# Expert MoE stage: two PSUM bank sets for gate/up, and the next expert's row transposes moved into the current expert's down projection; two semaphores dropped from the mixing stage

A Trainium2 kernel in raw Bass, reviewed for correctness before it was run.

## The reference

~~~python
import math
import jax, jax.numpy as jnp
from jax import lax
import numpy as np
D_MODEL = 1024
BATCH = 1
SEQ = 512
DEPTH = 1
DEC_BATCH = 1
DEC_SEQ = 2048
PAST_LEN = 128
GRID_W = 64
HEAD_DIM = 64
RWKV_WIDTH = 512
RWKV_HEADS = RWKV_WIDTH // HEAD_DIM
ATTN_WIDTH = D_MODEL - RWKV_WIDTH
ATTN_Q_HEADS = ATTN_WIDTH // HEAD_DIM
ATTN_KV_HEADS = 2
KV_WIDTH = ATTN_KV_HEADS * HEAD_DIM
W_LORA = 64
A_LORA = 64
G_LORA = 128
RWKV_COLS = 3 * RWKV_WIDTH + W_LORA + A_LORA + G_LORA
IN_COLS = RWKV_COLS + ATTN_WIDTH + 2 * KV_WIDTH
Q_BLOCK = 128
ROPE_THETA = 10000.0
ROPE_PAIRS = HEAD_DIM // 4
N_EXPERTS = 16
CAPACITY_FACTOR = 2
D_EXPERT = 1024
NORM_EPS = 1e-6
GN_EPS = 64e-5
kernel_name = "hymba_rwkv7_gqa_axial_ec_moe_encoder"
def rms_norm(x, gain, eps=NORM_EPS):
    xf = x.astype(jnp.float32)
    y = xf * lax.rsqrt(jnp.mean(xf * xf, axis=-1, keepdims=True) + eps)
    return (y * gain.astype(jnp.float32)).astype(x.dtype)
def axial_angles(n):
    rows = n // GRID_W
    row = jnp.repeat(jnp.arange(rows, dtype=jnp.float32), GRID_W)
    col = jnp.tile(jnp.arange(GRID_W, dtype=jnp.float32), rows)
    inv_freq = ROPE_THETA ** (-jnp.arange(ROPE_PAIRS, dtype=jnp.float32) / ROPE_PAIRS)
    return row[:, None] * inv_freq, col[:, None] * inv_freq
def rope_half(x, ang):
    cos = jnp.cos(ang)[None, :, None, :]
    sin = jnp.sin(ang)[None, :, None, :]
    x1, x2 = x[..., :ROPE_PAIRS], x[..., ROPE_PAIRS:]
    return jnp.concatenate([x1 * cos - x2 * sin, x2 * cos + x1 * sin], axis=-1)
def axial_rope(x, ang_row, ang_col):
    xf = x.astype(jnp.float32)
    half = HEAD_DIM // 2
    out = jnp.concatenate([rope_half(xf[..., :half], ang_row), rope_half(xf[..., half:], ang_col)], axis=-1)
    return out.astype(x.dtype)
def block_attention(q, k, v):
    b, n, hq, dh = q.shape
    hkv = k.shape[2]
    grp = hq // hkv
    nblk = n // Q_BLOCK
    qb = q.reshape(b, nblk, Q_BLOCK, hkv, grp, dh).transpose(1, 0, 2, 3, 4, 5)
    scale = 1.0 / math.sqrt(dh)
    def one_block(qi):
        s = jnp.einsum('bqkgd,bskd->bkgqs', qi, k).astype(jnp.float32) * scale
        p = jax.nn.softmax(s, axis=-1).astype(v.dtype)
        return jnp.einsum('bkgqs,bskd->bqkgd', p, v)
    out = lax.map(one_block, qb)
    return out.transpose(1, 0, 2, 3, 4, 5).reshape(b, n, hq * dh)
def centred_shift(x, taps):
    prev = jnp.pad(x[:, :-1], ((0, 0), (1, 0), (0, 0)))
    nxt = jnp.pad(x[:, 1:], ((0, 0), (0, 1), (0, 0)))
    return taps[0] * prev + taps[1] * x + taps[2] * nxt
def wkv7_scan(r, decay, k, v, kk_neg, kk_b, reverse):
    b, n, h, d = r.shape
    def step(state, inp):
        r_t, w_t, k_t, v_t, an_t, b_t = inp
        sa = jnp.einsum('bhij,bhj->bhi', state, an_t)
        state = (state * w_t[:, :, None, :] + sa[..., None] * b_t[:, :, None, :]
                 + v_t[..., None] * k_t[:, :, None, :])
        return state, jnp.einsum('bhij,bhj->bhi', state, r_t)
    s0 = jnp.zeros((b, h, d, d), jnp.float32)
    xs = tuple(jnp.swapaxes(t, 0, 1) for t in (r, decay, k, v, kk_neg, kk_b))
    _, ys = lax.scan(step, s0, xs, reverse=reverse)
    return jnp.swapaxes(ys, 0, 1)
def rwkv7_mix(feat, w0, w_lora_up, a0, a_lora_up, k_k, k_a, r_k, g_lora_up, ln_g, ln_b):
    f32 = jnp.float32
    b, n, _ = feat.shape
    feat = feat.astype(f32)
    splits = [RWKV_WIDTH, 2 * RWKV_WIDTH, 3 * RWKV_WIDTH,
              3 * RWKV_WIDTH + W_LORA, 3 * RWKV_WIDTH + W_LORA + A_LORA]
    r, k, v, wd, ad, gd = jnp.split(feat, splits, axis=-1)
    heads = lambda t: t.reshape(b, n, RWKV_HEADS, HEAD_DIM)
    kk = heads(k * k_k.astype(f32))
    kk = kk / jnp.maximum(jnp.linalg.norm(kk, axis=-1, keepdims=True), 1e-12)
    gate = jax.nn.sigmoid(gd) @ g_lora_up.astype(f32)
    tw = jnp.tanh(wd)
    y = jnp.zeros((b, n, RWKV_HEADS, HEAD_DIM), f32)
    k_bonus = jnp.zeros_like(k)
    for direction, reverse in ((0, False), (1, True)):
        w_log = -jax.nn.softplus(-(w0[direction].astype(f32) + tw @ w_lora_up[direction].astype(f32))) - 0.5
        decay = jnp.exp(-jnp.exp(w_log))
        a = jax.nn.sigmoid(a0[direction].astype(f32) + ad @ a_lora_up[direction].astype(f32))
        k_dir = k * (1.0 + (a - 1.0) * k_a.astype(f32))
        y = y + wkv7_scan(heads(r), heads(decay), heads(k_dir), heads(v), -kk, kk * heads(a), reverse)
        k_bonus = k_bonus + 0.5 * k_dir
    mu = jnp.mean(y, axis=-1, keepdims=True)
    var = jnp.mean(jnp.square(y - mu), axis=-1, keepdims=True)
    y = ((y - mu) * lax.rsqrt(var + GN_EPS)).reshape(b, n, RWKV_WIDTH) * ln_g.astype(f32) + ln_b.astype(f32)
    bonus = jnp.sum(heads(r) * heads(k_bonus) * r_k.astype(f32), axis=-1, keepdims=True) * heads(v)
    return (y + bonus.reshape(b, n, RWKV_WIDTH)) * gate
def expert_choice_moe(x, w_router, w_gate, w_up, w_down):
    b, n, d = x.shape
    num = b * n
    tokens = x.reshape(num, d)
    cap = CAPACITY_FACTOR * num // N_EXPERTS
    aff = jax.nn.softmax((tokens @ w_router).astype(jnp.float32), axis=-1)
    gates, idx = lax.top_k(aff.T, cap)
    xs = tokens[idx]
    hid = jax.nn.silu(jnp.einsum('ecd,edf->ecf', xs, w_gate)) * jnp.einsum('ecd,edf->ecf', xs, w_up)
    out = jnp.einsum('ecf,efd->ecd', hid, w_down) * gates[..., None].astype(x.dtype)
    y = jnp.zeros_like(tokens).at[idx.reshape(-1)].add(out.reshape(-1, d))
    return y.reshape(b, n, d)
def encoder_layer(x, norm1, w_in, shift_taps, w0, w_lora_up, a0, a_lora_up, k_k, k_a, r_k,
                  g_lora_up, ln_g, ln_b, q_norm, k_norm, w_out, norm2, w_router,
                  expert_w_gate, expert_w_up, expert_w_down):
    b, n, _ = x.shape
    proj = rms_norm(x, norm1) @ w_in
    rwkv_feat = centred_shift(proj[..., :RWKV_COLS], shift_taps)
    q, k, v = jnp.split(proj[..., RWKV_COLS:], [ATTN_WIDTH, ATTN_WIDTH + KV_WIDTH], axis=-1)
    ang_row, ang_col = axial_angles(n)
    q = axial_rope(rms_norm(q.reshape(b, n, ATTN_Q_HEADS, HEAD_DIM), q_norm), ang_row, ang_col)
    k = axial_rope(rms_norm(k.reshape(b, n, ATTN_KV_HEADS, HEAD_DIM), k_norm), ang_row, ang_col)
    v = v.reshape(b, n, ATTN_KV_HEADS, HEAD_DIM)
    attn_out = block_attention(q, k, v)
    rwkv_out = rwkv7_mix(rwkv_feat, w0, w_lora_up, a0, a_lora_up, k_k, k_a, r_k,
                         g_lora_up, ln_g, ln_b).astype(x.dtype)
    h = x + jnp.concatenate([rwkv_out, attn_out], axis=-1) @ w_out
    return h + expert_choice_moe(rms_norm(h, norm2), w_router, expert_w_gate, expert_w_up, expert_w_down)
def run_trunk(x, layer_params):
    for l in range(DEPTH):
        x = encoder_layer(x, *(p[l] for p in layer_params))
    return x
def setup_inputs(seed: int = 0) -> dict:
    key = jax.random.key(seed)
    ks = jax.random.split(key, 24)
    nrm = lambda i, shape: jax.random.normal(ks[i], shape, jnp.float32)
    base_taps = jnp.array([0.25, 0.5, 0.25], jnp.float32)[None, :, None]
    return {
        "x_prompt": nrm(0, (BATCH, SEQ, D_MODEL)),
        "x_sample": nrm(1, (DEC_BATCH, DEC_SEQ, D_MODEL)),
        "norm1": 1.0 + 0.1 * nrm(2, (DEPTH, D_MODEL)),
        "w_in": nrm(3, (DEPTH, D_MODEL, IN_COLS)) * D_MODEL ** -0.5,
        "shift_taps": base_taps + 0.05 * nrm(4, (DEPTH, 3, RWKV_COLS)),
        "w0": 0.5 * nrm(5, (DEPTH, 2, RWKV_WIDTH)),
        "w_lora_up": nrm(6, (DEPTH, 2, W_LORA, RWKV_WIDTH)) * 0.5 * W_LORA ** -0.5,
        "a0": 0.5 * nrm(7, (DEPTH, 2, RWKV_WIDTH)),
        "a_lora_up": nrm(8, (DEPTH, 2, A_LORA, RWKV_WIDTH)) * 0.5 * A_LORA ** -0.5,
        "k_k": 1.0 + 0.1 * nrm(9, (DEPTH, RWKV_WIDTH)),
        "k_a": 1.0 + 0.1 * nrm(10, (DEPTH, RWKV_WIDTH)),
        "r_k": 0.1 * nrm(11, (DEPTH, RWKV_HEADS, HEAD_DIM)),
        "g_lora_up": nrm(12, (DEPTH, G_LORA, RWKV_WIDTH)) * G_LORA ** -0.5,
        "ln_g": 1.0 + 0.1 * nrm(13, (DEPTH, RWKV_WIDTH)),
        "ln_b": 0.02 * nrm(14, (DEPTH, RWKV_WIDTH)),
        "q_norm": 1.0 + 0.1 * nrm(15, (DEPTH, HEAD_DIM)),
        "k_norm": 1.0 + 0.1 * nrm(16, (DEPTH, HEAD_DIM)),
        "w_out": nrm(17, (DEPTH, D_MODEL, D_MODEL)) * D_MODEL ** -0.5,
        "norm2": 1.0 + 0.1 * nrm(18, (DEPTH, D_MODEL)),
        "w_router": nrm(19, (DEPTH, D_MODEL, N_EXPERTS)) * D_MODEL ** -0.5,
        "expert_w_gate": nrm(20, (DEPTH, N_EXPERTS, D_MODEL, D_EXPERT)) * D_MODEL ** -0.5,
        "expert_w_up": nrm(21, (DEPTH, N_EXPERTS, D_MODEL, D_EXPERT)) * D_MODEL ** -0.5,
        "expert_w_down": nrm(22, (DEPTH, N_EXPERTS, D_EXPERT, D_MODEL)) * D_EXPERT ** -0.5,
    }
def reference(x_prompt, x_sample, norm1, w_in, shift_taps, w0, w_lora_up, a0, a_lora_up,
              k_k, k_a, r_k, g_lora_up, ln_g, ln_b, q_norm, k_norm, w_out, norm2, w_router,
              expert_w_gate, expert_w_up, expert_w_down):
    layer_params = (norm1, w_in, shift_taps, w0, w_lora_up, a0, a_lora_up, k_k, k_a, r_k,
                    g_lora_up, ln_g, ln_b, q_norm, k_norm, w_out, norm2, w_router,
                    expert_w_gate, expert_w_up, expert_w_down)
    y_prompt = run_trunk(x_prompt, layer_params)
    y_sample = run_trunk(x_sample, layer_params)
    return (y_prompt, y_sample)
_drawn_inputs = setup_inputs
def setup_inputs(seed=0):
    import zlib
    import numpy as np
    out = dict(_drawn_inputs(seed))
    spreads = {}
    factors = {'k_k': 2.928, 'ln_b': 6.368, 'q_norm': 6.8, 'k_norm': 5.412}
    for name, (base, spread) in spreads.items():
        noise = np.random.default_rng([zlib.crc32(name.encode()), seed]).standard_normal(out[name].shape)
        drawn = base * np.exp(spread * noise) if base else spread * noise
        out[name] = __import__('jax').numpy.asarray(drawn.astype(out[name].dtype))
    for name, factor in factors.items():
        out[name] = (out[name] * factor).astype(out[name].dtype)
    return out
~~~

## The kernel before

This version passed the check below.

Parts that the change does not touch are left out, as marked.

~~~python
from contextlib import ExitStack
import numpy as np
import concourse.bass as bass
from concourse import mybir
F32 = mybir.dt.float32
F32R = mybir.dt.float32r
BF16 = mybir.dt.bfloat16
I32 = mybir.dt.int32
U32 = mybir.dt.uint32
ALU = mybir.AluOpType
ACT = mybir.ActivationFunctionType
AX = mybir.AxisListType
P = 128
D = 1024
DC = D // P
NS, NP_ = 2048, 512
N = NS + NP_
NT = N // P
HD = 64
RW = 512
RC = 1792
FT = RC // P
QH, KVH = 8, 2
NH = QH + KVH
QK = NH * HD
AC = QK + KVH * HD
NCOL = N + 4
EPS = 1e-6
def opened(nc, ctx):
    def sb(name, shape, dt=F32):
        return ctx.enter_context(nc.sbuf_tensor(name, shape, dt))
    def ps(name, shape=(P, 512), dt=F32):
        return ctx.enter_context(nc.psum_tensor(name, list(shape), dt))
    def sems(names, prefix=""):
        handles = {n: nc.alloc_semaphore(name=prefix + n) for n in names.split()}
# ... lines 36 to 333 left out
GH = QH // KVH
SCALE = HD ** -0.5
def attention(nc, qT, KT, VS, mixT, first_tile, n_tiles, name):
# ... lines 337 to 339 left out
    LAG = 7
# ... lines 341 to 561 left out
C = 64
NCH = N // C
TB = 256
NB = N // TB
WPB = TB // C
DMAS = 3 * WPB
RT = RW // P
KAPPA = float(np.exp(-0.5))
W_R, W_K, W_V, W_WA, W_G = 0, 4, 8, 12, 13
def rwkv_inputs(nc, w_in, shift_taps, w0, w_lora_up, a0, a_lora_up, k_k, k_a, r_k, g_lora_up, xT_hi, xT_lo, ops, vals, gateT, bonusT, WC):
    with ExitStack() as ctx:
# ... lines 573 to 590 left out
        pX = ctx.enter_context(nc.psum_tensor("c_pX", [P, RT, TB], F32))
        pY = ctx.enter_context(nc.psum_tensor("c_pY", [P, RT, TB], F32))
# ... lines 593 to 700 left out
        def _(dve):
# ... lines 702 to 712 left out
            with dve.Fori(0, NB) as i:
# ... lines 714 to 739 left out
                for d in range(2):
# ... lines 741 to 750 left out
                    else:
                        dve.tensor_tensor(ch(e), bc(ch(c)[:, :, C - 1:C], [P, RT * TB // C, C]), ch(c), ALU.subtract).then_inc(s["c_dch"], 1)
                        k += 1
                        step(k)
                        dve.tensor_tensor(u[:], e[:], sg[:], ALU.add).then_inc(s["c_v"], 1)
                    dve.wait_ge(s["c_v"], 3 * n + 1)
                    dve.sem_inc(s["c_scan"], 1)
# ... lines 758 to 827 left out
DSTEPS = FT + 3 + 2 + 1 + 2 + 2 + 2
LEVELS = [2, 4, 8, 16, 32]
NL = len(LEVELS)
OP_A, OP_R, OP_B, OP_K, OP_V = range(5)
def recurrence(nc, ops, vals, WC, yT):
    with ExitStack() as ctx:
# ... lines 834 to 867 left out
        def _(pool):
            identity(nc, pool, ident[:, 0, :], s["d_m"])
            k = 2
            for d in range(2):
                for tile, op in ((strict[:, d, :], ALU.is_gt), (upto[:, d, :], ALU.is_ge)):
# ... lines 873 to 875 left out
                    sg = 1 - 2 * d
                    pool.affine_select(out=tile, in_=tile, compare_op=op, fill=0.0, base=0, pattern=[[sg, P]], channel_multiplier=-sg).then_inc(s["d_m"], 1)
                    k += 1
                for l, m in enumerate([1] + LEVELS):
# ... lines 880 to 886 left out
                    for base, sg in ((-lo, 1), (lo + m - 1, -1)):
                        pool.affine_select(out=flat, in_=flat, compare_op=ALU.is_ge, fill=0.0, base=base,
                                           pattern=[[-sg * 2 * m, P // (2 * m)], [0, 2 * m]], channel_multiplier=sg).then_inc(s["d_m"], 1)
                        k += 1
                        pool.wait_ge(s["d_m"], k)
# ... lines 892 to 900 left out
        def _(act):
# ... lines 902 to 904 left out
            with act.Fori(0, NCH // 2) as i:
                for par in range(2):
# ... lines 907 to 917 left out
                    for g in range(2):
                        act.wait_ge(s["d_zs"], 2 * n + g + 1)
                        act.activation(zs[g][:], q4(bank[g][3]), ACT.Copy).then_inc(s["d_zsc"], 1)
                    for g in range(2):
                        act.wait_ge(s["d_u"], 2 * n + g + 1)
                        act.activation(uu[g][:], q4(bank[g][0]), ACT.Copy).then_inc(s["d_uc"], 1)
                    for g in range(2):
                        act.wait_ge(s["d_yo"], 2 * n + g + 1)
# ... lines 926 to 936 left out
        def _(dve):
# ... lines 938 to 950 left out
            with dve.Fori(0, NCH) as n:
                for g in range(2):
                    dve.wait_ge(s["d_ab"], 2 * n + g + 1)
                    dve.tensor_tensor(bm[g][:], q4(bank[g][0]), b4(strict[:, g:g + 1, :]), ALU.mult).then_inc(s["d_bm"], 1)
                for g in range(2):
                    dve.wait_ge(s["d_bm"], 2 * n + g + 1)
                    dve.tensor_tensor(yy[g][:], bm[g][:], b4(beside[:, 1 - g, 0:1, :]), ALU.mult)
                    dve.wait_ge(s["d_ta"], 2 * n + g + 1)
                    dve.tensor_tensor(zz[g][:], q4(bank[g][0]), b4(beside[:, g, 0:1, :]), ALU.mult).then_inc(s["d_dch"], 1)
                    dve.wait_ge(s["d_dch"], 2 * n + g + 1)
                    dve.tensor_tensor(yy[g][:], yy[g][:], b4(ident[:]), ALU.add)
                    dve.tensor_tensor(zz[g][:], zz[g][:], b4(ident[:]), ALU.add).then_inc(s["d_init"], 1)
                dve.wait_ge(s["d_init"], 2 * n + 2)
                for l in range(NL):
                    for g in range(2):
                        dve.wait_ge(s["d_P"], 2 * NL * n + 2 * l + g + 1)
                        dve.tensor_tensor(pm[g][:], q4(bank[g][0]), b4(beside[:, g, l + 1:l + 2, :]), ALU.mult).then_inc(s["d_Pe"], 1)
                    for g in range(2):
                        dve.wait_ge(s["d_ZY"], 2 * NL * n + 2 * l + g + 1)
                        if l < NL - 1:
                            dve.tensor_tensor(zz[g][:], zz[g][:], q4(bank[g][1]), ALU.add)
                        dve.tensor_tensor(yy[g][:], yy[g][:], q4(bank[g][2]), ALU.add).then_inc(s["d_ZYe"], 1)
                for g in range(2):
                    dve.wait_ge(s["d_sn"], 2 * n + g + 1)
                    dve.tensor_tensor(tmp[g][:], st[g][:], q4(bank[g][2]), ALU.add).then_inc(s["d_tmp"], 1)
                    dve.wait_ge(s["d_tmp"], 2 * n + g + 1)
                    w = n if g == 0 else NCH - 1 - n
# ... lines 978 to 980 left out
        def _(pe):
            pe.wait_ge(s["d_z"], 1)
            pe.wait_ge(s["d_dm"], 1)
            with pe.Fori(0, NCH // 2) as i:
                for par in range(2):
# ... lines 986 to 988 left out
                    def products(g, to, pairs):
# ... lines 990 to 992 left out
                        return mm
                    def turned(g, to, a):
                        for j in range(RT):
                            mm = pe.transpose(bank[g][to][:, j * P:(j + 1) * P], a[:, j, :], ident[:, 0, :])
# ... lines 997 to 1005 left out
                    for g in range(2):
                        pe.wait_ge(s["d_bm"], 2 * n + g + 1)
                        turned(g, 0, bm[g]).then_inc(s["d_ta"], 1)
                        pe.wait_ge(s["d_craw"], 2 * n + g + 1)
                        turned(g, 1, op[g][OP_B])
                        turned(g, 2, op[g][OP_K])
                        turned(g, 3, op[g][OP_V]).then_inc(s["d_tt"], 1)
                    for g in range(2):
                        pe.wait_ge(s["d_tc"], 2 * n + g + 1)
# ... lines 1015 to 1036 left out
NE = 16
GN_EPS = 64e-5
def mix_and_route(nc, x, w_out, ln_g, ln_b, norm2, w_router, yT, gateT, bonusT, mixT, out, hn_rows, logits):
    with ExitStack() as ctx:
# ... lines 1041 to 1049 left out
        mean1 = sb("e_mean1", [P, P])
        y2 = sb("e_y2", [P, 2, 2, RT, P])
        gb = sb("e_gb", [P, 2, 2, RT, P])
        at = sb("e_at", [P, 2, RT, P])
        x_in = sb("e_x", [P, 2, D])
        y = sb("e_y", [P, RT, P])
        dv = sb("e_dv", [P, RT, P])
        sq = sb("e_sq", [P, RT, P])
        sdv = sb("e_sdv", [P, RT, P])
        rw = sb("e_rw", [P, RT, P])
        mh = sb("e_mh", [P, 2, DC, P], F32R)
        ml = sb("e_ml", [P, 2, DC, P], F32R)
        h = sb("e_h", [P, 2, D])
        junk = sb("e_junk", [P, D])
        sm = sb("e_sm", [P, 4])
        hn = sb("e_hn", [P, 2, D])
        hT = sb("e_hT", [P, DC, P])
        lt = sb("e_lt", [P, P])
        pM = ps("e_pM")
        pV = ps("e_pV")
        pO = [ps(f"e_pO{k}") for k in range(2)]
        pT = [ps(f"e_pT{k}") for k in range(2)]
        pL = ps("e_pL")
        pR = ps("e_pR")
        s = sems("e_par e_cst e_wr e_hi e_lo e_ld0 e_ld1 e_free e_y e_mean e_dv e_sq e_var e_sd e_d1 e_d2 e_d3 e_d4 e_d5 e_rw e_mh e_ml e_ah e_al"
                 " e_o e_h e_ss e_sd2 e_rs e_hn e_st0 e_st1 e_tr e_hT e_lg e_lt e_lt2 e_lout e_mid e_mc e_x0 e_x1")
        block = ctx.enter_context(nc.Block())
        flat = lambda m: m.rearrange("p j t -> p (j t)")
        pj = lambda k: bc(ln[:, k, :].rearrange("p (j o) -> p j o", o=1), [P, RT, P])
        @block.sync
        def _(sp):
            sp.dma_start(gain[:], norm2.partition_broadcast(P)).then_inc(s["e_par"], 16)
            sp.dma_start(wr[:], w_router.rearrange("(c p) e -> p c e", p=P)).then_inc(s["e_par"], 16)
            for k, v in enumerate((ln_g, ln_b)):
                sp.dma_start(ln[:, k, :], v.rearrange("(j p) -> p j", p=P), allow_slow_non_contiguous=True).then_inc(s["e_par"], 16)
            for c in range(DC):
                if c:
                    sp.wait_ge(s["e_lo"], c)
                sp.dma_start(w_raw[:], w_out[c * P:(c + 1) * P, :]).then_inc(s["e_wr"], 16)
            def load(i, b):
                if live(i):
                    tok = bass.ds((2 * i + b) * P, P)
                    ld = s[f"e_ld{b}"]
                    sp.wait_ge(s["e_free"], 2 * i + b + 1)
                    sp.sem_inc(s["e_mid"], 1)
                    for d in range(2):
                        sp.dma_start(y2[:, b, d, :, :], yT[d, :, :, tok].rearrange("j p t -> p j t")).then_inc(ld, 16)
                    for k, v in enumerate((gateT, bonusT)):
                        sp.dma_start(gb[:, b, k, :, :], v[:, :, tok].rearrange("j p t -> p j t")).then_inc(ld, 16)
# ... lines 1099 to 1108 left out
        def _(pool):
            pool.memset(eps[:, 0:1], EPS).then_inc(s["e_cst"], 1)
            pool.memset(eps[:, 1:2], GN_EPS).then_inc(s["e_cst"], 1)
            identity(nc, pool, ident[:], s["e_mc"])
            for c in range(DC):
                pool.wait_ge(s["e_hi"], c + 1)
                pool.tensor_tensor(w_lo[:, c, :], w_raw[:], w_hi[:, c, :].bitcast(F32), ALU.subtract).then_inc(s["e_lo"], 1)
            def step(i, b):
                if live(i):
                    t = 2 * i + b
                    pool.wait_ge(s[f"e_ld{b}"], 80 * (i + 1))
                    pool.tensor_tensor(y[:], y2[:, b, 0, :, :], y2[:, b, 1, :, :], ALU.add).then_inc(s["e_y"], 1)
                    pool.wait_ge(s["e_dv"], t + 1)
                    pool.tensor_tensor(sq[:], dv[:], dv[:], ALU.mult).then_inc(s["e_sq"], 1)
                    pool.wait_ge(s["e_ah"], t + 1)
                    pool.tensor_tensor(ml[:, b, RT:, :], at[:, b, :, :], mh[:, b, RT:, :].bitcast(F32), ALU.subtract).then_inc(s["e_al"], 1)
            steps(pool, step)
        @block.scalar
        def _(act):
            for c in range(DC):
                act.wait_ge(s["e_wr"], 16 * (c + 1))
                act.activation(w_hi[:, c, :], w_raw[:], ACT.Copy).then_inc(s["e_hi"], 1)
            act.wait_ge(s["e_cst"], 2)
            act.wait_ge(s["e_d5"], 1)
            for b in range(2):
                act.sem_inc(s[f"e_st{b}"], 32)
# ... lines 1135 to 1141 left out
            def attention_high(i, b):
                if live(i):
                    act.wait_ge(s[f"e_ld{b}"], 80 * (i + 1))
                    act.wait_ge(s["e_o"], 2 * i + b + 1)
                    act.activation(mh[:, b, RT:, :], at[:, b, :, :], ACT.Copy).then_inc(s["e_ah"], 1)
            def rwkv_high(i, b):
                if live(i):
                    t = 2 * i + b
                    act.wait_ge(s["e_var"], t + 1)
                    act.activation(flat(sdv[:]), pV[:], ACT.Sqrt, bias=eps[:, 1:2]).then_inc(s["e_sd"], 1)
                    act.wait_ge(s["e_rw"], t + 1)
                    act.activation(mh[:, b, 0:RT, :], rw[:], ACT.Copy).then_inc(s["e_mh"], 1)
            def store(i, b):
                if live(i):
# ... lines 1156 to 1159 left out
                    act.dma_start(hn_rows[tok, :], hn[:, b, :]).then_inc(s[f"e_st{b}"], 16)
            def turned(i, b):
                if live(i):
                    t = 2 * i + b
# ... lines 1164 to 1167 left out
            def logits_out(i, b):
                if live(i):
                    t = 2 * i + b
                    act.wait_ge(s["e_lg"], t + 1)
                    act.activation(lt[0:NE, :], pL[0:NE, 0:P], ACT.Copy).then_inc(s["e_lt"], 1)
            def step(i, b):
                square(*lag(i, b, 2))
# ... lines 1175 to 1183 left out
        def _(dve):
# ... lines 1185 to 1188 left out
            last = dve.memset(sm[:], 0.0)
            last.then_inc(s["e_d5"], 1)
            dve.sem_inc(s["e_free"], 2)
            dve.wait_ge(s["e_par"], 64)
            dve.sem_inc(s["e_h"], 2)
            def residual(i, b):
# ... lines 1195 to 1201 left out
            def centre(i, b):
                if live(i):
                    dve.wait_ge(s["e_mean"], 2 * i + b + 1)
                    dve.tensor_tensor(flat(dv[:]), flat(y[:]), pM[:], ALU.subtract).then_inc(s["e_dv"], 1)
            def normed(i, b):
                if live(i):
# ... lines 1208 to 1213 left out
            def rwkv(i, b):
                if live(i):
                    t = 2 * i + b
                    dve.wait_ge(s["e_sd"], t + 1)
                    dve.reciprocal(sdv[:], sdv[:]).then_inc(s["e_d1"], 1)
                    dve.wait_ge(s["e_d1"], t + 1)
                    dve.tensor_tensor(rw[:], dv[:], sdv[:], ALU.mult).then_inc(s["e_d2"], 1)
                    dve.wait_ge(s["e_d2"], 4 * t + 1)
                    dve.tensor_tensor(rw[:], rw[:], pj(0), ALU.mult).then_inc(s["e_d2"], 1)
                    dve.wait_ge(s["e_d2"], 4 * t + 2)
                    dve.tensor_tensor(rw[:], rw[:], pj(1), ALU.add).then_inc(s["e_d2"], 1)
                    dve.wait_ge(s["e_d2"], 4 * t + 3)
                    dve.tensor_tensor(rw[:], rw[:], gb[:, b, 1, :, :], ALU.add).then_inc(s["e_d2"], 1)
                    dve.wait_ge(s["e_d2"], 4 * t + 4)
                    dve.tensor_tensor(rw[:], rw[:], gb[:, b, 0, :, :], ALU.mult).then_inc(s["e_rw"], 1)
                    dve.wait_ge(s["e_rw"], t + 1)
                    dve.wait_ge(s["e_al"], t + 1)
                    dve.sem_inc(s["e_free"], 1)
                    dve.wait_ge(s["e_mh"], t + 1)
                    dve.tensor_tensor(ml[:, b, 0:RT, :], rw[:], mh[:, b, 0:RT, :].bitcast(F32), ALU.subtract).then_inc(s["e_ml"], 1)
            def logits_in(i, b):
                if live(i):
                    t = 2 * i + b
                    dve.wait_ge(s["e_lt2"], t + 1)
                    dve.tensor_copy(logits[:, bass.ds(t, 1), :], pR[:, 0:NE].rearrange("p (o e) -> p o e", o=1)).then_inc(s["e_lout"], 1)
            def step(i, b):
                residual(*lag(i, b, 2))
# ... lines 1241 to 1246 left out
        def _(pe):
            pe.wait_ge(s["e_d5"], 1)
            pe.wait_ge(s["e_mc"], 2)
            pe.wait_ge(s["e_lo"], DC)
            pe.wait_ge(s["e_par"], 64)
            pe.sem_inc(s["e_o"], 2)
            def product(i, b, k):
                if live(i):
                    t = 2 * i + b
                    if k == 0:
                        pe.wait_ge(s["e_ml"], t + 1)
                        pe.wait_ge(s["e_al"], t + 1)
                        pe.wait_ge(s["e_h"], t + 2)
                    for c in range(DC):
# ... lines 1261 to 1264 left out
            def step(i, b):
                if live(i):
                    pe.wait_ge(s["e_y"], 2 * i + b + 1)
                    pe.matmul(pM[:], mean1[:], flat(y[:]), start=True, stop=True).then_inc(s["e_mean"], 1)
                il, bl = lag(i, b, 3)
                if live(il):
# ... lines 1271 to 1275 left out
                if live(i):
                    pe.wait_ge(s["e_sq"], 2 * i + b + 1)
                    pe.matmul(pV[:], mean1[:], flat(sq[:]), start=True, stop=True).then_inc(s["e_var"], 1)
                product(*lag(i, b, 1), 1)
                if live(il):
                    pe.wait_ge(s["e_lt"], 2 * il + bl + 1)
                    pe.wait_ge(s["e_lout"], 2 * il + bl + 1)
                    pe.transpose(pR[:, 0:P], lt[:], ident[:]).then_inc(s["e_lt2"], 1)
                i2, b2 = lag(i, b, 2)
                if live(i2):
# ... lines 1286 to 1291 left out
F = 1024
CAP_S, CAP_P = 2 * NS // NE, 2 * NP_ // NE
CAP = CAP_S + CAP_P
TS, TP = NS // P, NP_ // P
G2 = 2 * NE
BITS = 30
FAR = 4096.0
def choose(nc, logits, aff_rows, index):
    with ExitStack() as ctx:
# ... lines 1301 to 1304 left out
        A = sb("f_A", [P, G2, TS])
# ... lines 1306 to 1358 left out
        def _(dve):
# ... lines 1360 to 1379 left out
            did(dve.tensor_reduce(mxv[:], logits[:], AX.X, ALU.max))
            dve.tensor_tensor(aff[:], logits[:], bc(mxv[:].rearrange("p (t o) -> p t o", o=1), [P, NT, NE]), ALU.subtract).then_inc(s["f_sub"], 1)
            dve.wait_ge(s["f_exp"], 1)
            did(dve.tensor_reduce(den[:], aff[:], AX.X, ALU.add))
            did(dve.reciprocal(den[:], den[:]))
            dve.tensor_tensor(aff[:], aff[:], bc(den[:].rearrange("p (t o) -> p t o", o=1), [P, NT, NE]), ALU.mult).then_inc(s["f_sub"], 1)
            dve.wait_ge(s["f_sub"], 2)
            dve.tensor_copy(A[:, 0:NE, :], aff[:, 0:TS, :].rearrange("p t e -> p e t"))
            did(dve.tensor_copy(A[:, NE:, 0:TP], aff[:, TS:, :].rearrange("p t e -> p e t")))
            base = v
            with dve.Fori(0, BITS) as r:
                def at(k):
                    dve.wait_ge(s["f_v"], 8 * r + base + k)
                dve.scalar_tensor_tensor(out=cand[:], in0=low[:], scalar=bit[:, 0:1], in1=low[:], op0=ALU.bitwise_or, op1=ALU.bitwise_or).then_inc(s["f_v"], 1)
                at(1)
                dve.tensor_tensor(cmp_[:], A[:], g3(cand[:].bitcast(F32)), ALU.is_ge).then_inc(s["f_v"], 1)
# ... lines 1396 to 1403 left out
                at(5)
                dve.tensor_tensor(low[:], low[:], bits[:], ALU.bitwise_or).then_inc(s["f_v"], 1)
                at(6)
                dve.tensor_scalar(bit[:, 1:2], bit[:, 0:1], 1, None, ALU.logical_shift_right).then_inc(s["f_v"], 1)
# ... lines 1408 to 1415 left out
            def prefix(m, k):
                did(dve.tensor_tensor_scan(fl(cum), notfirst[:], fl(m), 0.0, ALU.mult, ALU.add))
                dve.tensor_copy(selb[:], m[:])
                dve.tensor_tensor(cumb[:], cum[:], m[:], ALU.subtract).then_inc(s["f_pre"], 1)
                dve.wait_ge(s["f_pos"], k)
            prefix(eq, 1)
# ... lines 1422 to 1449 left out
        def _(pe):
            pe.wait_ge(s["f_v"], 1)
            with pe.Fori(0, BITS) as r:
                pe.wait_ge(s["f_cnt"], r + 1)
                pe.matmul(pC[:, 0:G2], onesf[:], cnt[:], start=True, stop=True).then_inc(s["f_count"], 1)
            pe.wait_ge(s["f_cnt"], BITS + 1)
            pe.matmul(pC[:, 0:G2], onesf[:], cnt[:], start=True, stop=True).then_inc(s["f_count"], 1)
            for k in range(2):
                pe.wait_ge(s["f_pre"], k + 1)
                pe.matmul(pP[:], before[:], fl(selb), start=True, stop=False)
                pe.matmul(pP[:], onesb[:], fl(cumb), start=False, stop=True).then_inc(s["f_pos"], 1)
            pe.sem_inc(s["f_hused"], 2)
            with pe.Fori(0, NE // 2) as i:
# ... lines 1463 to 1472 left out
                    pe.wait_ge(s["f_id"], e + 1)
                    pe.sem_inc(s["f_hused"], 1)
WB = 256
NWB = F // WB
SLOT = [(0, P), (1, P), (2, CAP_P)]
def experts(nc, w_gate, w_up, w_down, hn_rows, aff_rows, index, out):
    with ExitStack() as ctx:
        sb, ps, sems = opened(nc, ctx)
        ident = sb("g_id", [P, P])
        raw = sb("g_raw", [P, 2, DC, WB])
        w_hi = sb("g_whi", [P, 2, DC, WB], F32R)
        w_lo = sb("g_wlo", [P, 2, DC, WB], F32R)
        idx_in = sb("g_idxi", [P, 3], U32)
        idx_out = sb("g_idxo", [P, 3], U32)
        rows = [sb(f"g_x{k}", [P, D]) for k in range(3)]
        gates = [sb(f"g_g{k}", [P, NE]) for k in range(3)]
        gate = sb("g_gate", [P, 2, 3])
        xh = sb("g_xh", [P, DC, CAP], F32R)
        xl = sb("g_xl", [P, DC, CAP], F32R)
        sg = sb("g_sg", [P, 2, CAP])
        hid = sb("g_hid", [P, 2, CAP])
        hh = sb("g_hh", [P, DC, CAP], F32R)
        hl = sb("g_hl", [P, DC, CAP], F32R)
        o = [sb(f"g_o{k}", [P, D]) for k in range(3)]
        pG = [ps(f"g_pG{k}") for k in range(2)]
        pU = [ps(f"g_pU{k}") for k in range(2)]
        pD = [ps(f"g_pD{k}") for k in range(3)]
        pT = pG + pU
        s = sems("g_c g_w0 g_w1 g_hi g_lo g_gu g_sg g_t g_hid g_hh g_hl g_ga g_tr g_xh g_xl g_dn g_dv g_sc g_seen g_idx g_i2 g_gt g_wfree g_ofree g_mark g_pad")
        block = ctx.enter_context(nc.Block())
        mats = (w_gate, w_up, w_down)
        plan = [(m, c) for c in range(NWB) for m in (0, 1)] + [(2, c) for c in range(NWB)]
        NBK = len(plan)
        NTR = 6
        chunks = [(k, n, c) for k, n in SLOT for c in range(DC)]
        @block.sync
        def _(sp):
            with sp.Fori(0, NE) as e:
                for q, (m, c) in enumerate(plan):
                    sp.wait_ge(s["g_wfree"], NBK * e + q + 1)
                    sp.sem_inc(s["g_seen"], 1)
                    sp.dma_start(raw[:, q % 2, :, :], mats[m][bass.ds(e, 1), :, c * WB:(c + 1) * WB].rearrange("o (k p) f -> p (o k) f", p=P))\
                      .then_inc(s[f"g_w{q % 2}"], 16)
        @block.gpsimd
        def _(pool):
            identity(nc, pool, ident[:], s["g_c"])
            def gather(e, before):
                pool.tensor_copy(idx_in[:, :], index[:, bass.ds(e, 1), :].rearrange("p o k -> p (o k)")).then_inc(s["g_idx"], 1)
                pool.wait_ge(s["g_idx"], before + 1)
                pool.sem_inc(s["g_mark"], 1)
                for k, n in SLOT:
                    pool.indirect_dma_start(rows[k][0:n, :], None, hn_rows, bass.IndirectOffsetOnAxis(ap=idx_in[0:n, k:k + 1], axis=0)).then_inc(s["g_ga"], 16)
                for k, n in SLOT:
                    pool.indirect_dma_start(gates[k][0:n, :], None, aff_rows, bass.IndirectOffsetOnAxis(ap=idx_in[0:n, k:k + 1], axis=0)).then_inc(s["g_ga"], 16)
            def scatter(e):
                pool.tensor_copy(idx_out[:, :], index[:, bass.ds(e, 1), :].rearrange("p o k -> p (o k)")).then_inc(s["g_i2"], 1)
                pool.wait_ge(s["g_i2"], e + 1)
                pool.wait_ge(s["g_dv"], 3 * NWB * (e + 1) + 3)
                pool.sem_inc(s["g_mark"], 1)
                for k, n in SLOT:
                    pool.indirect_dma_start(out, bass.IndirectOffsetOnAxis(ap=idx_out[0:n, k:k + 1], axis=0), o[k][0:n, :], None,
                                            compute_op=ALU.add).then_inc(s["g_sc"], 16)
                pool.wait_ge(s["g_sc"], 48 * (e + 1))
                pool.sem_inc(s["g_ofree"], 1)
            gather(0, 0)
            with pool.Fori(0, NE - 1) as e:
                pool.wait_ge(s["g_tr"], NTR * (e + 1))
                pool.wait_ge(s["g_gt"], e + 1)
                gather(e + 1, e + 1)
                scatter(e)
            scatter(NE - 1)
        @block.scalar
        def _(act):
            act.sem_inc(s["g_dv"], 3)
            act.sem_inc(s["g_gu"], 2)
            with act.Fori(0, NE) as e:
                def high(q):
                    act.wait_ge(s[f"g_w{q % 2}"], 16 * (NBK // 2 * e + q // 2 + 1))
                    act.wait_ge(s["g_gu"], NBK * e + q + 1)
                    act.activation(w_hi[:, q % 2, :, :], raw[:, q % 2, :, :], ACT.Copy).then_inc(s["g_hi"], 1)
                high(0)
                for r in range(NTR):
                    act.wait_ge(s["g_tr"], NTR * e + r + 1)
                    k, n, c = chunks[4 * r]
                    act.activation(xh[:, c:c + 4, k * P:k * P + n], pT[r % 4][:].rearrange("p (c t) -> p c t", c=4)[:, :, 0:n], ACT.Copy).then_inc(s["g_xh"], 1)
                for q, (m, c) in enumerate(plan):
                    if q + 1 < NBK:
                        high(q + 1)
                    if m == 1:
                        act.wait_ge(s["g_gu"], NBK * e + q + 2)
                        for k in range(2):
                            last = act.activation(sg[:, k, :], pG[k][:, 0:CAP], ACT.Sigmoid)
                        last.then_inc(s["g_sg"], 1)
                        act.wait_ge(s["g_hid"], NWB * e + c + 2)
                        act.activation(hh[:, 2 * c:2 * c + 2, :], hid[:], ACT.Copy).then_inc(s["g_hh"], 1)
                    if m == 2:
                        if c == 0:
                            act.wait_ge(s["g_ofree"], e + 1)
                            act.wait_ge(s["g_gt"], e + 1)
                        for k, n in SLOT:
                            act.wait_ge(s["g_dn"], 3 * (NWB * e + c) + k + 1)
                            act.activation(o[k][0:n, c * WB:(c + 1) * WB], pD[k][0:n, 0:WB], ACT.Copy, scale=gate[0:n, 0, k:k + 1]).then_inc(s["g_dv"], 1)
        @block.vector
        def _(dve):
            dve.sem_inc(s["g_wfree"], 2)
            dve.sem_inc(s["g_hid"], 1)
            dve.sem_inc(s["g_ofree"], 1)
            dve.memset(rows[2][CAP_P:, :], 0.0).then_inc(s["g_pad"], 1)
            with dve.Fori(0, NE) as e:
                def low(q):
                    dve.wait_ge(s["g_hi"], NBK * e + q + 1)
                    dve.tensor_tensor(w_lo[:, q % 2, :, :], raw[:, q % 2, :, :], w_hi[:, q % 2, :, :].bitcast(F32), ALU.subtract).then_inc(s["g_lo"], 1)
                    dve.wait_ge(s["g_lo"], NBK * e + q + 1)
                    dve.sem_inc(s["g_wfree"], 1)
                low(0)
                dve.wait_ge(s["g_ga"], 96 * (e + 1))
                dve.wait_ge(s["g_dv"], 3 * NWB * e + 3)
                for k, n in SLOT:
                    last = dve.tensor_copy(gate[0:n, 0, k:k + 1], gates[k][0:n, bass.ds(e, 1)])
                last.then_inc(s["g_gt"], 1)
                for r in range(NTR):
                    dve.wait_ge(s["g_xh"], NTR * e + r + 1)
                    k, n, c = chunks[4 * r]
                    dve.tensor_tensor(xl[:, c:c + 4, k * P:k * P + n], pT[r % 4][:].rearrange("p (c t) -> p c t", c=4)[:, :, 0:n],
                                      xh[:, c:c + 4, k * P:k * P + n].bitcast(F32), ALU.subtract).then_inc(s["g_xl"], 1)
                for q, (m, c) in enumerate(plan):
                    if q + 1 < NBK:
                        low(q + 1)
                    if m == 1:
                        dve.wait_ge(s["g_sg"], NWB * e + c + 1)
                        for k in range(2):
                            last = dve.tensor_tensor(sg[:, k, :], sg[:, k, :], pG[k][:, 0:CAP], ALU.mult)
                        last.then_inc(s["g_t"], 1)
                        dve.wait_ge(s["g_t"], NWB * e + c + 1)
                        dve.wait_ge(s["g_gu"], NBK * e + q + 3)
                        for k in range(2):
                            last = dve.tensor_tensor(hid[:, k, :], sg[:, k, :], pU[k][:, 0:CAP], ALU.mult)
                        last.then_inc(s["g_hid"], 1)
                        dve.wait_ge(s["g_hh"], NWB * e + c + 1)
                        dve.tensor_tensor(hl[:, 2 * c:2 * c + 2, :], hid[:], hh[:, 2 * c:2 * c + 2, :].bitcast(F32), ALU.subtract).then_inc(s["g_hl"], 1)
        @block.tensor
        def _(pe):
            pe.wait_ge(s["g_c"], 2)
            pe.wait_ge(s["g_pad"], 1)
            with pe.Fori(0, NE) as e:
                pe.wait_ge(s["g_ga"], 96 * (e + 1))
                pe.wait_ge(s["g_hid"], NWB * e + 1)
                for r in range(NTR):
                    if r >= 4:
                        pe.wait_ge(s["g_xl"], NTR * e + r - 3)
                    for j, (k, n, c) in enumerate(chunks[4 * r:4 * r + 4]):
                        mm = pe.transpose(pT[r % 4][:, j * P:(j + 1) * P], rows[k][:, c * P:(c + 1) * P], ident[:])
                    mm.then_inc(s["g_tr"], 1)
                pe.wait_ge(s["g_xl"], NTR * (e + 1))
                for q, (m, c) in enumerate(plan):
                    pe.wait_ge(s["g_lo"], NBK * e + q + 1)
                    if m < 2:
                        if m == 0:
                            pe.wait_ge(s["g_hid"], NWB * e + c + 1)
                        for k in range(2):
                            for d in range(DC):
                                for j, (w, x) in enumerate(((w_hi, xh), (w_hi, xl), (w_lo, xh))):
                                    mm = pe.matmul((pG, pU)[m][k][:, 0:CAP], w[:, q % 2, d, k * P:(k + 1) * P], x[:, d, :], start=(d == 0 and j == 0),
                                                   stop=(d == DC - 1 and j == 2))
                        mm.then_inc(s["g_gu"], 1)
                    else:
                        if c == 0:
                            pe.wait_ge(s["g_hl"], NWB * (e + 1))
                        for k, n in SLOT:
                            pe.wait_ge(s["g_dv"], 3 * (NWB * e + c) + k + 1)
                            for d in range(DC):
                                for j, (x, w) in enumerate(((hh, w_hi), (hh, w_lo), (hl, w_hi))):
                                    mm = pe.matmul(pD[k][0:n, 0:WB], x[:, d, k * P:k * P + n], w[:, q % 2, d, :], start=(d == 0 and j == 0),
                                                   stop=(d == DC - 1 and j == 2))
                            mm.then_inc(s["g_dn"], 1)
                        pe.wait_ge(s["g_dn"], 3 * (NWB * e + c + 1))
                        pe.sem_inc(s["g_gu"], 1)
def program(nc, ins, out):
    dram = lambda name, shape: nc.dram_tensor(name, list(shape), F32).ap()
    xT_hi, xT_lo = dram("xT_hi", [DC, P, NCOL]), dram("xT_lo", [DC, P, NCOL])
    qT = dram("qT", [NT, P, QH * P])
    mixT = dram("mixT", [D, N])
    ops = dram("ops", [2, NCH, P, 4, RT, C])
    vals = dram("vals", [NCH, P, RT, C])
    gateT, bonusT = dram("gateT", [RT, P, N]), dram("bonusT", [RT, P, N])
    yT = dram("yT", [2, RT, P, N])
    hn_rows = dram("hn_rows", [N, D])
    aff_rows = dram("aff_rows", [N, NE])
    with ExitStack() as ctx:
        KT = ctx.enter_context(nc.sbuf_tensor("KT", [P, 4, N], F32R))
        VS = ctx.enter_context(nc.sbuf_tensor("VS", [P, NT, KVH, P], F32R))
        attention_inputs(nc, ins["x"], ins["norm1"], ins["w_in"], ins["q_norm"], ins["k_norm"], ins["rope"], xT_hi, xT_lo, qT, KT, VS)
        attention(nc, qT, KT, VS, mixT, 0, NS // P, "sa")
        attention(nc, qT, KT, VS, mixT, NS // P, NP_ // P, "pa")
    with ExitStack() as ctx:
        WC = ctx.enter_context(nc.sbuf_tensor("WC", [P, 2, NB, 16], F32))
        rwkv_inputs(nc, ins["w_in"], ins["shift_taps"], ins["w0"], ins["w_lora_up"], ins["a0"], ins["a_lora_up"], ins["k_k"], ins["k_a"],
                    ins["r_k"], ins["g_lora_up"], xT_hi, xT_lo, ops, vals, gateT, bonusT, WC)
        recurrence(nc, ops, vals, WC, yT)
    with ExitStack() as ctx:
        logits = ctx.enter_context(nc.sbuf_tensor("logits", [P, NT, NE], F32))
        index = ctx.enter_context(nc.sbuf_tensor("index", [P, NE, 3], U32))
# ... lines 1675 to 1678 left out
def rope_table():
    inv_freq = np.float32(10000.0) ** (-np.arange(16, dtype=np.float32) / 16)
    tabs = []
    for n in (NS, NP_):
        row = np.repeat(np.arange(n // 64, dtype=np.float32), 64)[:, None] * inv_freq
        col = np.tile(np.arange(64, dtype=np.float32), n // 64)[:, None] * inv_freq
# ... lines 1685 to 1688 left out
def kernel(x_prompt, x_sample, norm1, w_in, shift_taps, w0, w_lora_up, a0, a_lora_up, k_k, k_a, r_k, g_lora_up, ln_g, ln_b,
# ... lines 1690 to 1700 left out
    ins = {name: nc.dram_tensor(name, a.shape, F32, kind="ExternalInput").ap() for name, a in arrays.items()}
    out = nc.dram_tensor("out", [N, D], F32, kind="ExternalOutput").ap()
# ... lines 1703 to 1706 left out
~~~

## The change

The expert stage now uses all eight PSUM banks, so gate/up chunks alternate between banks 0–3 and 4–7 and the PE can start a chunk while the previous one is still being activated. The down projection uses banks 4–6. This frees banks 0–3 for transposing the next expert's gathered rows while the current expert finishes. The first weight block of the next expert is also split early, and the last expert is peeled off as a tail. Two semaphore names are removed from `mix_and_route`.

~~~diff
--- before.py
+++ after.py
@@ -1070,9 +1070,9 @@
         pO = [ps(f"e_pO{k}") for k in range(2)]
         pT = [ps(f"e_pT{k}") for k in range(2)]
         pL = ps("e_pL")
         pR = ps("e_pR")
-        s = sems("e_par e_cst e_wr e_hi e_lo e_ld0 e_ld1 e_free e_y e_mean e_dv e_sq e_var e_sd e_d1 e_d2 e_d3 e_d4 e_d5 e_rw e_mh e_ml e_ah e_al"
+        s = sems("e_par e_cst e_wr e_hi e_lo e_ld0 e_ld1 e_free e_y e_mean e_dv e_sq e_var e_sd e_d1 e_d2 e_d5 e_rw e_mh e_ml e_ah e_al"
                  " e_o e_h e_ss e_sd2 e_rs e_hn e_st0 e_st1 e_tr e_hT e_lg e_lt e_lt2 e_lout e_mid e_mc e_x0 e_x1")
         block = ctx.enter_context(nc.Block())
         flat = lambda m: m.rearrange("p j t -> p (j t)")
         pj = lambda k: bc(ln[:, k, :].rearrange("p (j o) -> p j o", o=1), [P, RT, P])
@@ -1493,19 +1493,25 @@
         hid = sb("g_hid", [P, 2, CAP])
         hh = sb("g_hh", [P, DC, CAP], F32R)
         hl = sb("g_hl", [P, DC, CAP], F32R)
         o = [sb(f"g_o{k}", [P, D]) for k in range(3)]
-        pG = [ps(f"g_pG{k}") for k in range(2)]
-        pU = [ps(f"g_pU{k}") for k in range(2)]
-        pD = [ps(f"g_pD{k}") for k in range(3)]
-        pT = pG + pU
+        bank = [ps(f"g_p{k}") for k in range(8)]
+        pG, pU = [bank[0:2], bank[4:6]], [bank[2:4], bank[6:8]]
+        pD = bank[4:7]
+        pT = bank[0:4]
         s = sems("g_c g_w0 g_w1 g_hi g_lo g_gu g_sg g_t g_hid g_hh g_hl g_ga g_tr g_xh g_xl g_dn g_dv g_sc g_seen g_idx g_i2 g_gt g_wfree g_ofree g_mark g_pad")
         block = ctx.enter_context(nc.Block())
         mats = (w_gate, w_up, w_down)
         plan = [(m, c) for c in range(NWB) for m in (0, 1)] + [(2, c) for c in range(NWB)]
         NBK = len(plan)
         NTR = 6
         chunks = [(k, n, c) for k, n in SLOT for c in range(DC)]
+        def experts_of(engine, expert):
+            with engine.Fori(0, NE - 1) as e:
+                expert(e, True)
+            expert(NE - 1, False)
+        def rounds(m, c):
+            return range(2 * c, 2 * c + 2) if m == 2 and 2 * c < NTR else ()
         @block.sync
         def _(sp):
             with sp.Fori(0, NE) as e:
                 for q, (m, c) in enumerate(plan):
@@ -1544,96 +1550,118 @@
         @block.scalar
         def _(act):
             act.sem_inc(s["g_dv"], 3)
             act.sem_inc(s["g_gu"], 2)
-            with act.Fori(0, NE) as e:
-                def high(q):
-                    act.wait_ge(s[f"g_w{q % 2}"], 16 * (NBK // 2 * e + q // 2 + 1))
-                    act.wait_ge(s["g_gu"], NBK * e + q + 1)
-                    act.activation(w_hi[:, q % 2, :, :], raw[:, q % 2, :, :], ACT.Copy).then_inc(s["g_hi"], 1)
-                high(0)
-                for r in range(NTR):
-                    act.wait_ge(s["g_tr"], NTR * e + r + 1)
-                    k, n, c = chunks[4 * r]
-                    act.activation(xh[:, c:c + 4, k * P:k * P + n], pT[r % 4][:].rearrange("p (c t) -> p c t", c=4)[:, :, 0:n], ACT.Copy).then_inc(s["g_xh"], 1)
+            def high(e, q):
+                act.wait_ge(s[f"g_w{q % 2}"], 16 * (NBK // 2 * e + q // 2 + 1))
+                act.wait_ge(s["g_gu"], NBK * e + q + 1)
+                act.activation(w_hi[:, q % 2, :, :], raw[:, q % 2, :, :], ACT.Copy).then_inc(s["g_hi"], 1)
+            def turned(e, r):
+                act.wait_ge(s["g_tr"], NTR * e + r + 1)
+                k, n, c = chunks[4 * r]
+                act.activation(xh[:, c:c + 4, k * P:k * P + n], pT[r % 4][:].rearrange("p (c t) -> p c t", c=4)[:, :, 0:n], ACT.Copy).then_inc(s["g_xh"], 1)
+            def expert(e, more):
                 for q, (m, c) in enumerate(plan):
                     if q + 1 < NBK:
-                        high(q + 1)
+                        high(e, q + 1)
+                    elif more:
+                        high(e + 1, 0)
                     if m == 1:
                         act.wait_ge(s["g_gu"], NBK * e + q + 2)
                         for k in range(2):
-                            last = act.activation(sg[:, k, :], pG[k][:, 0:CAP], ACT.Sigmoid)
+                            last = act.activation(sg[:, k, :], pG[c % 2][k][:, 0:CAP], ACT.Sigmoid)
                         last.then_inc(s["g_sg"], 1)
-                        act.wait_ge(s["g_hid"], NWB * e + c + 2)
+                        act.wait_ge(s["g_hid"], NWB * e + c + 3)
                         act.activation(hh[:, 2 * c:2 * c + 2, :], hid[:], ACT.Copy).then_inc(s["g_hh"], 1)
                     if m == 2:
+                        if more:
+                            for r in rounds(m, c):
+                                turned(e + 1, r)
                         if c == 0:
                             act.wait_ge(s["g_ofree"], e + 1)
                             act.wait_ge(s["g_gt"], e + 1)
                         for k, n in SLOT:
                             act.wait_ge(s["g_dn"], 3 * (NWB * e + c) + k + 1)
                             act.activation(o[k][0:n, c * WB:(c + 1) * WB], pD[k][0:n, 0:WB], ACT.Copy, scale=gate[0:n, 0, k:k + 1]).then_inc(s["g_dv"], 1)
+            high(0, 0)
+            for r in range(NTR):
+                turned(0, r)
+            experts_of(act, expert)
         @block.vector
         def _(dve):
             dve.sem_inc(s["g_wfree"], 2)
-            dve.sem_inc(s["g_hid"], 1)
+            dve.sem_inc(s["g_hid"], 2)
             dve.sem_inc(s["g_ofree"], 1)
             dve.memset(rows[2][CAP_P:, :], 0.0).then_inc(s["g_pad"], 1)
-            with dve.Fori(0, NE) as e:
-                def low(q):
-                    dve.wait_ge(s["g_hi"], NBK * e + q + 1)
-                    dve.tensor_tensor(w_lo[:, q % 2, :, :], raw[:, q % 2, :, :], w_hi[:, q % 2, :, :].bitcast(F32), ALU.subtract).then_inc(s["g_lo"], 1)
-                    dve.wait_ge(s["g_lo"], NBK * e + q + 1)
-                    dve.sem_inc(s["g_wfree"], 1)
-                low(0)
+            def low(e, q):
+                dve.wait_ge(s["g_hi"], NBK * e + q + 1)
+                dve.tensor_tensor(w_lo[:, q % 2, :, :], raw[:, q % 2, :, :], w_hi[:, q % 2, :, :].bitcast(F32), ALU.subtract).then_inc(s["g_lo"], 1)
+                dve.wait_ge(s["g_lo"], NBK * e + q + 1)
+                dve.sem_inc(s["g_wfree"], 1)
+            def turned(e, r):
+                dve.wait_ge(s["g_xh"], NTR * e + r + 1)
+                k, n, c = chunks[4 * r]
+                dve.tensor_tensor(xl[:, c:c + 4, k * P:k * P + n], pT[r % 4][:].rearrange("p (c t) -> p c t", c=4)[:, :, 0:n],
+                                  xh[:, c:c + 4, k * P:k * P + n].bitcast(F32), ALU.subtract).then_inc(s["g_xl"], 1)
+            def expert(e, more):
                 dve.wait_ge(s["g_ga"], 96 * (e + 1))
                 dve.wait_ge(s["g_dv"], 3 * NWB * e + 3)
                 for k, n in SLOT:
                     last = dve.tensor_copy(gate[0:n, 0, k:k + 1], gates[k][0:n, bass.ds(e, 1)])
                 last.then_inc(s["g_gt"], 1)
-                for r in range(NTR):
-                    dve.wait_ge(s["g_xh"], NTR * e + r + 1)
-                    k, n, c = chunks[4 * r]
-                    dve.tensor_tensor(xl[:, c:c + 4, k * P:k * P + n], pT[r % 4][:].rearrange("p (c t) -> p c t", c=4)[:, :, 0:n],
-                                      xh[:, c:c + 4, k * P:k * P + n].bitcast(F32), ALU.subtract).then_inc(s["g_xl"], 1)
                 for q, (m, c) in enumerate(plan):
                     if q + 1 < NBK:
-                        low(q + 1)
+                        low(e, q + 1)
+                    elif more:
+                        low(e + 1, 0)
                     if m == 1:
                         dve.wait_ge(s["g_sg"], NWB * e + c + 1)
                         for k in range(2):
-                            last = dve.tensor_tensor(sg[:, k, :], sg[:, k, :], pG[k][:, 0:CAP], ALU.mult)
+                            last = dve.tensor_tensor(sg[:, k, :], sg[:, k, :], pG[c % 2][k][:, 0:CAP], ALU.mult)
                         last.then_inc(s["g_t"], 1)
                         dve.wait_ge(s["g_t"], NWB * e + c + 1)
                         dve.wait_ge(s["g_gu"], NBK * e + q + 3)
                         for k in range(2):
-                            last = dve.tensor_tensor(hid[:, k, :], sg[:, k, :], pU[k][:, 0:CAP], ALU.mult)
+                            last = dve.tensor_tensor(hid[:, k, :], sg[:, k, :], pU[c % 2][k][:, 0:CAP], ALU.mult)
                         last.then_inc(s["g_hid"], 1)
                         dve.wait_ge(s["g_hh"], NWB * e + c + 1)
                         dve.tensor_tensor(hl[:, 2 * c:2 * c + 2, :], hid[:], hh[:, 2 * c:2 * c + 2, :].bitcast(F32), ALU.subtract).then_inc(s["g_hl"], 1)
+                    if more:
+                        for r in rounds(m, c):
+                            turned(e + 1, r)
+            low(0, 0)
+            for r in range(NTR):
+                turned(0, r)
+            experts_of(dve, expert)
         @block.tensor
         def _(pe):
             pe.wait_ge(s["g_c"], 2)
             pe.wait_ge(s["g_pad"], 1)
-            with pe.Fori(0, NE) as e:
-                pe.wait_ge(s["g_ga"], 96 * (e + 1))
-                pe.wait_ge(s["g_hid"], NWB * e + 1)
-                for r in range(NTR):
-                    if r >= 4:
-                        pe.wait_ge(s["g_xl"], NTR * e + r - 3)
-                    for j, (k, n, c) in enumerate(chunks[4 * r:4 * r + 4]):
-                        mm = pe.transpose(pT[r % 4][:, j * P:(j + 1) * P], rows[k][:, c * P:(c + 1) * P], ident[:])
-                    mm.then_inc(s["g_tr"], 1)
+            def turn(e, r):
+                if r == 0:
+                    pe.wait_ge(s["g_ga"], 96 * (e + 1))
+                    pe.wait_ge(s["g_hid"], NWB * e + 1)
+                if r >= 4:
+                    pe.wait_ge(s["g_xl"], NTR * e + r - 3)
+                for j, (k, n, c) in enumerate(chunks[4 * r:4 * r + 4]):
+                    mm = pe.transpose(pT[r % 4][:, j * P:(j + 1) * P], rows[k][:, c * P:(c + 1) * P], ident[:])
+                mm.then_inc(s["g_tr"], 1)
+            def expert(e, more):
                 pe.wait_ge(s["g_xl"], NTR * (e + 1))
                 for q, (m, c) in enumerate(plan):
+                    if more:
+                        for r in rounds(m, c):
+                            turn(e + 1, r)
                     pe.wait_ge(s["g_lo"], NBK * e + q + 1)
                     if m < 2:
                         if m == 0:
                             pe.wait_ge(s["g_hid"], NWB * e + c + 1)
+                            if c == 1:
+                                pe.wait_ge(s["g_dv"], 3 * NWB * e + 3)
                         for k in range(2):
                             for d in range(DC):
                                 for j, (w, x) in enumerate(((w_hi, xh), (w_hi, xl), (w_lo, xh))):
-                                    mm = pe.matmul((pG, pU)[m][k][:, 0:CAP], w[:, q % 2, d, k * P:(k + 1) * P], x[:, d, :], start=(d == 0 and j == 0),
+                                    mm = pe.matmul((pG, pU)[m][c % 2][k][:, 0:CAP], w[:, q % 2, d, k * P:(k + 1) * P], x[:, d, :], start=(d == 0 and j == 0),
                                                    stop=(d == DC - 1 and j == 2))
                         mm.then_inc(s["g_gu"], 1)
                     else:
                         if c == 0:
@@ -1646,8 +1674,11 @@
                                                    stop=(d == DC - 1 and j == 2))
                             mm.then_inc(s["g_dn"], 1)
                         pe.wait_ge(s["g_dn"], 3 * (NWB * e + c + 1))
                         pe.sem_inc(s["g_gu"], 1)
+            for r in range(NTR):
+                turn(0, r)
+            experts_of(pe, expert)
 def program(nc, ins, out):
     dram = lambda name, shape: nc.dram_tensor(name, list(shape), F32).ap()
     xT_hi, xT_lo = dram("xT_hi", [DC, P, NCOL]), dram("xT_lo", [DC, P, NCOL])
     qT = dram("qT", [NT, P, QH * P])
~~~

## The check

The check is the build for the chip, then a run in the instruction-level simulator with its race detector on. The run must end, and the outputs must be finite and agree with the reference within bounds. The ways it can end:

A. it passes
B. a data race: two accesses to the same memory (SBUF, PSUM or DRAM) that nothing orders, a PSUM bank conflict among them
C. a semaphore race: a wait that different increments can meet, or an increment or clear that is not ordered with a wait and can change what the wait sees
D. deadlock or hang: instructions wait on each other for ever, whether the build finds the cycle, the simulator stops, or the run times out
E. NaN or inf turns up in an output or on the way
F. wrong values: finite, but they differ from the reference by more than the check allows
G. a read of memory that was never written or still holds another tile's data, or an access out of bounds
H. the build refuses the kernel: no space, an operand or instruction that the hardware rules do not allow, or a check of the builder such as low-precision accumulation
I. the chip stops the program with an error

## The review, before the run

Constants: `NWB`=4, `NBK`=12, `NTR`=6, `CAP`=320. The plan is gate/up alternating for q=0..7, then down for q=8..11. `rounds` gives turns 0,1 at q=8, 2,3 at q=9 and 4,5 at q=10.

**PSUM reuse (highest risk).** `g_hid` now starts at 2, so its value is 2 + 4e + chunks done.
- Gate chunk c waits `NWB * e + c + 1`, so c−1 chunks of this expert are done. That covers chunk c−2, the last user of the same bank set.
- At c=0 the wait covers chunk 2 of the previous expert. The transposes in banks 0–3 are covered by `g_xl >= NTR * (e + 1)`.
- At c=1 it covers chunk 3 of the previous expert, bank 7 included. The previous `pD` reads in banks 4–6 are closed by the new `g_dv >= 3 * NWB * e + 3`: 3 initial plus 12 evacuations per expert.
- `turn(e+1, 0)` waits `g_hid >= 4(e+1)+1`, so three chunks are done. Chunk 2, the last user of banks 0–3, has been read by ACT and DVE.
- Turns 4 and 5 reuse banks 0 and 1 after `g_xl >= 6(e+1)+1` and `+2`. DVE subtracts after ACT's copy, so both readers are finished.
- Down writes banks 4–6 only after `g_hl >= NWB * (e + 1)`, which follows the chunk 3 reads. Later blocks wait per slot on `g_dv`.
- Eight [128,512] fp32 tensors fill PSUM exactly; `mix_and_route` already holds eight.
- Transposes and open accumulation groups never share a bank, so no start flag clears a live group.

**Other waits on shifted counts.** ACT's hid wait moved from `+ 2` to `+ 3`, matching the new start, so it still means hid(c) exists. It also frees `sg` for the next sigmoid.

**xh and xl.** ACT overwrites `xh` for e+1 at q=8. It has already passed `high(e, 9)`, which needs `g_gu >= 12e+10`: 2 initial plus q=0..7 complete, so every gate/up matmul has finished. DVE's `xl` write follows `g_xh`.

**Weights.** `high(e + 1, 0)` waits `g_gu >= 12e+13`, so q=10, the last user of slot 0, is done. `low(e + 1, 0)` follows through `g_hi`. SP reloads `raw` by `g_wfree` as before.

**Gather and gate.** Pool starts `gather(e+1)` after `g_tr >= 6(e+1)` and `g_gt >= e+1`. The old rows, gates and `idx_in` are then consumed, and both `g_ga` waiters have passed. DVE rewrites `gate` only after `g_dv >= 12e+3`.

**Deadlock.** The early turns need `gather(e+1)`. That needs only DVE's gate copy at the start of expert e and `scatter(e-1)`, which waits on the previous expert's evacuations. PE issues turns before its `g_lo` wait, and ACT serves `turned` before evacuating that block. PE q=9 needs c=0's evacuation and, through its `g_lo` wait, `low(e,9)`. `high(e+1,0)` at ACT q=11 needs PE q=10, whose `g_dv` needs c=1's evacuations, already made. DVE's q=8 `turned` follows `low(e,9)`, which needs only PE q=7. No cycle.

**Totals.** Loop plus tail gives 16 experts. `g_tr`, `g_xh` and `g_xl` each reach 6 + 15·6 = 96, which is what expert 15 waits for. `g_dv` ends at 195, the value `scatter(15)` needs. `g_hi` and `g_lo` reach 192: 1 + 15·12 + 11.

**Scoping.** `turned` and `turn` unpack `k, n, c` locally, so the plan's `c` survives. Passing `e + 1` into expressions follows Pool's `gather(e + 1, e + 1)`; the tail passes a plain integer.

**Numerics and initialisation.** The arithmetic and matmul order within each group are unchanged. The zeroed tail of `rows[2]` is never overwritten, because gathers write `[0:n]`.

**Least trust.** Two places: the removed `e_d3`/`e_d4`, because parts of `mix_and_route` are not shown, and the cross-expert handover of banks 4–7 at c=1. The visible code uses only `e_d1`, `e_d2` and `e_d5`; a hidden use would be a build-time lookup failure. The handover is closed by the `g_dv` and `g_hid` waits above.

Chances: A 89%, B 4%, C 1%, D 2%, E 0.5%, F 1%, G 0.5%, H 2%, I 0%.

Forecast: A

## The result

The version passed the check.

## Why

The pass agrees with the ordering traced from the code. Both versions passed, and no version with a wait removed was run, so every slip below is not run.

**Counts around `g_hid`.** The start moved to 2 and the wait in front of ACT's `hh` copy to `NWB * e + c + 3`.
- After chunk c the value is 2 + 4e + c + 1, so that wait still means that `hid` holds chunk c.
- PE's unchanged `NWB * e + c + 1` now means c−1 chunks of this expert are done, which covers chunk c−2, the last user of the same bank set.
- If the start were 2 and ACT kept `+ 2`, ACT could copy `hid` before DVE wrote chunk c.
- If the start were 1 with `+ 3`, ACT would wait for chunk c+1. DVE produces that chunk only after its `g_hh` wait for chunk c, so both would stop.

**Banks 0–3.** The first turn for expert e+1 waits for `g_hid` at 4(e+1)+1 = 2 + 4e + 3, so three chunks are done. Chunk 2 is the last user of banks 0–3, and chunk 3 uses 4–7. Turns 4 and 5 come back to banks 0 and 1 after `pe.wait_ge(s["g_xl"], NTR * e + r - 3)`. DVE's subtract follows ACT's copy, so both readers are finished.

**Banks 4–7.** The down projection writes 4–6 after `g_hl`, which follows chunk 3's reads. The next expert's gate chunk c=1 waits for `g_dv`: 3 initial plus 12 evacuations per expert. That order also follows from older code. DVE waits for the same count at the head of `expert`, then runs `low(e, 1)`, and PE needs that block for q=1, before q=2. The new wait therefore states an order that already holds.

**`xh` and `xl`.** The copies for e+1 begin at q=8. PE queues those transposes after the q=7 matmuls, and ACT has passed `high(e, 9)`, which needs `g_gu` at 12e+10, so q=0..7 are complete. Starting at q=7, with ACT's copies directly after its `high` call as they stand now, would let ACT write `xh` under the last up matmuls. PE would already have issued the transposes, and ACT would have seen only q=0..6 complete.

**Placement of DVE's `turned`.** It runs in the same down blocks as the turns. Suppose it stood after q=11, behind `low(e + 1, 0)`. PE would wait at q=10 for `g_xl`. DVE would wait for `g_hi` from `high(e + 1, 0)`. ACT would not reach that call: at q=10 its `turned(e + 1, 4)` waits for `g_tr` from the transposes that PE holds back. That is a deadlock.

**Weights and tail.** `high(e + 1, 0)` needs `g_gu` at 12e+13, so q=10, the last user of weight slot 0, is finished. The work before the loop, fifteen looped experts and the tail bring `g_tr`, `g_xh` and `g_xl` to 96, `g_hi` and `g_lo` to 192 and `g_dv` to 195.

**Dropped names.** The build succeeded, so no code that it traced looks up `e_d3` or `e_d4`.

**Not settled.** The pass does not show which waits are strictly needed, nor how much time the overlap saves.

## On a chip

The code orders every traced reuse of a PSUM bank by semaphores, but no chip run is shown, so timing, speed and the precision of the float32r products there stay open. The Trainium skill's PSUM page says that two engines on one bank and quadrant at once raise an error and can return wrong data on trn2, so a PSUM order missed by the detector could show there.

## The review in hindsight

The forecast was right. The step that decided it was reading each wait against its shifted start: `g_hid` as "2 + 4e + chunks done", then the last user of each bank set before every new writer. The deadlock paragraph walked the main cross-expert waits from q=8 to q=11 and found no cycle.

Two small points were incomplete. The review said the previous `pD` reads "are closed by the new `g_dv >= 3 * NWB * e + 3`" and then listed that handover among the places of least trust. DVE's own wait for the same count, ahead of `low(e, 1)`, already orders it through `g_lo`. Following that chain would have lowered the doubt there. The deadlock paragraph's "needs only" for `gather(e+1)` also left out Pool's `g_tr` wait, which the earlier turns meet and another paragraph names. The other doubtful place, the removed names, depended on lines left out and was reasonably kept open.

## What to carry to other kernels

When a semaphore's starting value changes to allow one more stage in flight, recompute every wait on it: some must move with the start, and others must stay to gain the slack. When work for the next trip moves into the current one, name the last user of each buffer and bank that it overwrites, and find the wait that covers it. Then walk all engines through the moved blocks in code order, because a consumer placed a few steps later can close a cycle.
